# A change to a kernel

A Trainium2 kernel in Tile for eight cores. Each change is traced through the code before it is run; then its result is given, and at the end why.

## The inputs

From the reference program:

~~~python
D_MODEL = 1024
BATCH = 1
SEQ = 1024
DEPTH = 2
N_MIXERS = 2
N_LRU = (DEPTH + 1) // 2
N_FOX = DEPTH // 2
D_RNN = D_MODEL
LRU_BLOCKS = 16
LRU_BLOCK_DIM = D_RNN // LRU_BLOCKS
CONV_WIDTH = 4
LRU_C = 8.0
N_HEADS = 16
HEAD_DIM = D_MODEL // N_HEADS
Q_BLOCK = 128
D_FF = 4 * D_MODEL
EPS = 1e-6
NEG_INF = -1e30
kernel_name = "hawk_fox_interleaved_trunk"
_drawn_inputs = setup_float32
def setup_float32(seed: int = 0) -> dict:
    key = jax.random.key(0)
    ks = jax.random.split(key, 20)
    f32 = jnp.float32
    nrm = lambda k, shape, fan_in: jax.random.normal(k, shape, f32) * (fan_in ** -0.5)
    a0 = jax.random.uniform(ks[12], (N_LRU, D_RNN), f32, minval=0.9, maxval=0.999)
    return {
        "x": jax.random.normal(ks[0], (BATCH, SEQ, D_MODEL), f32),
        "mix_norm": 1.0 + 0.02 * jax.random.normal(ks[1], (DEPTH, D_MODEL), f32),
        "mlp_norm": 1.0 + 0.02 * jax.random.normal(ks[2], (DEPTH, D_MODEL), f32),
        "mlp_w1": nrm(ks[3], (DEPTH, D_MODEL, D_FF), D_MODEL),
        "mlp_w2": nrm(ks[4], (DEPTH, D_FF, D_MODEL), D_FF),
        "lru_w_in": nrm(ks[5], (N_LRU, D_MODEL, 2 * D_RNN), D_MODEL),
        "lru_conv_w": nrm(ks[6], (N_LRU, CONV_WIDTH, D_RNN), CONV_WIDTH),
        "lru_conv_b": 0.02 * jax.random.normal(ks[7], (N_LRU, D_RNN), f32),
        "lru_w_r": nrm(ks[8], (N_LRU, LRU_BLOCKS, LRU_BLOCK_DIM, LRU_BLOCK_DIM), LRU_BLOCK_DIM),
        "lru_b_r": 0.1 * jax.random.normal(ks[9], (N_LRU, LRU_BLOCKS, LRU_BLOCK_DIM), f32),
        "lru_w_i": nrm(ks[10], (N_LRU, LRU_BLOCKS, LRU_BLOCK_DIM, LRU_BLOCK_DIM), LRU_BLOCK_DIM),
        "lru_b_i": 0.1 * jax.random.normal(ks[11], (N_LRU, LRU_BLOCKS, LRU_BLOCK_DIM), f32),
        "lru_lambda": jnp.log(a0) - jnp.log1p(-a0),
        "lru_w_out": nrm(ks[13], (N_LRU, D_RNN, D_MODEL), D_RNN),
        "fox_w_in": nrm(ks[14], (N_FOX, D_MODEL, 3 * D_MODEL + N_HEADS), D_MODEL),
        "fox_b_f": jax.random.uniform(ks[15], (N_FOX, N_HEADS), f32, minval=1.0, maxval=6.0),
        "fox_q_gain": 1.0 + 0.02 * jax.random.normal(ks[16], (N_FOX, HEAD_DIM), f32),
        "fox_k_gain": 1.0 + 0.02 * jax.random.normal(ks[17], (N_FOX, HEAD_DIM), f32),
        "fox_w_out": nrm(ks[18], (N_FOX, D_MODEL, D_MODEL), D_MODEL),
    }
def setup_float32(seed=0):
    import zlib
    import numpy as np
    out = dict(_drawn_inputs(seed))
    spreads = {}
    factors = {'mix_norm': 4.195,
     'lru_b_r': 5.683,
     'lru_b_i': 3.745,
     'fox_q_gain': 8.0,
     'fox_k_gain': 8.0,
     'mlp_norm': 3.873}
    for name, (base, spread) in spreads.items():
        noise = np.random.default_rng([zlib.crc32(name.encode()), seed]).standard_normal(out[name].shape)
        drawn = base * np.exp(spread * noise) if base else spread * noise
        out[name] = __import__('jax').numpy.asarray(drawn.astype(out[name].dtype))
    for name, factor in factors.items():
        out[name] = (out[name] * factor).astype(out[name].dtype)
    return out
def setup_inputs():
    return {k: jnp.asarray(v).astype(jnp.bfloat16) for k, v in setup_float32(0).items()}
~~~

## The kernel

This version passes the check below. Lines that stand in the diff are not repeated here, as marked.

~~~python
import numpy as np
import ml_dtypes
import concourse.bass as bass
import concourse.tile as tile
from concourse import mybir
BF = mybir.dt.bfloat16
F32 = mybir.dt.float32
AF = mybir.ActivationFunctionType
OP = mybir.AluOpType
AX = mybir.AxisListType
P = 128
S = 1024
CHUNKS = ((0, 256), (256, 768), (768, 1024))
ALL8 = ("core_a", "core_b", "hbm")
GROUPS = [list(range(8))]
def input_shard_spec():
    return {
        "x": (None, None, ALL8),
        "mix_norm": (None, ALL8),
        "mlp_norm": (None, ALL8),
        "mlp_w1": (None, None, ALL8),
        "mlp_w2": (None, ALL8, None),
        "lru_conv_w": (None, None, ALL8),
        "lru_conv_b": (None, ALL8),
        "lru_w_r": (None, ALL8, None, None),
        "lru_b_r": (None, ALL8, None),
        "lru_w_i": (None, ALL8, None, None),
        "lru_b_i": (None, ALL8, None),
        "lru_lambda": (None, ALL8),
        "lru_w_out": (None, None, ALL8),
        "fox_b_f": (None, ALL8),
        "fox_w_out": (None, None, ALL8),
    }
def _consts():
    i = np.arange(P)
    ident = np.eye(P)
    blk = (i[:, None] // 64 == i[None, :] // 64).astype(np.float64)
    msk = np.where(i[None, :] > i[:, None], -1e30, 0.0)
    c = np.concatenate([ident, blk, msk], 1).astype(ml_dtypes.bfloat16)
    u = (i[:, None] <= i[None, :]).astype(np.float32)
    return c, u
def kernel(tc: tile.TileContext, ins: dict, outs: list) -> None:
    nc = tc.nc
    PE, V, A, G = nc.tensor, nc.vector, nc.scalar, nc.gpsimd
    out = outs[0][0]
    cdat, udat = _consts()
    cdram = nc.inline_tensor(cdat, name="cconst")
    udram = nc.inline_tensor(udat, name="uconst")
    x = ins["x"][0]
    with (
# ... lines 51 to 61 stand in the diff
            nc.sync.dma_start(out=xr[:, a:e, :], in_=xsrc[:, a:e, :])
        cc_t = wp.tile([P, 3 * P], BF, name="cc_t")
        nc.scalar.dma_start(out=cc_t[:], in_=cdram[:, :])
        ident, blkones, msk = cc_t[:, 0:P], cc_t[:, P:2 * P], cc_t[:, 2 * P:3 * P]
        vr0 = wp.tile([4, P], BF, name="vr0")
        G.dma_start(out=vr0[0:2, :], in_=ins["mix_norm"][:, :])
        G.dma_start(out=vr0[2:4, :], in_=ins["mlp_norm"][:, :])
        pid_s = nc.sync.partition_id()
        w_in = wp.tile([P, 8, 2, P], BF, name="w_in")
        wi = ins["lru_w_in"][0].rearrange("(k p) c -> p k c", p=P)
        nc.sync.dma_start(out=w_in[:, :, 1, :], in_=wi[:, :, bass.ds(pid_s * P + 1024, P)])
        nc.sync.dma_start(out=w_in[:, :, 0, :], in_=wi[:, :, bass.ds(pid_s * P, P)])
        vrow = wp.tile([32, P], BF, name="vrow")
        V.memset(vrow[:], 0.0)
        nc.sync.dma_start(out=vrow[0:4, :], in_=ins["lru_conv_w"][0])
        nc.sync.dma_start(out=vrow[4:5, :], in_=ins["lru_conv_b"][:, :])
        nc.sync.dma_start(out=vrow[5:6, :], in_=ins["lru_b_r"].rearrange("a b c -> a (b c)"))
        nc.sync.dma_start(out=vrow[6:7, :], in_=ins["lru_b_i"].rearrange("a b c -> a (b c)"))
        nc.sync.dma_start(out=vrow[7:8, :], in_=ins["lru_lambda"][:, :])
        for t in range(2):
            nc.sync.dma_start(out=vrow[8:9, t * 64:t * 64 + 64], in_=ins["fox_q_gain"][:, :])
            nc.sync.dma_start(out=vrow[9:10, t * 64:t * 64 + 64], in_=ins["fox_k_gain"][:, :])
        wri = wp.tile([P, 2, P], BF, name="wri")
        V.memset(wri[:], 0.0)
        for j, nm in enumerate(["lru_w_r", "lru_w_i"]):
            for t in range(2):
                G.dma_start(out=wri[t * 64:t * 64 + 64, j, t * 64:t * 64 + 64], in_=ins[nm][0, t])
        ut = wp.tile([P, P], F32, name="ut")
        bfb = wp.tile([P, 2], BF, name="bfb")
        lw_out = wp.tile([P, 8, P], BF, name="lw_out")
        w1 = [wp.tile([P, 8, 512], BF, name=f"w1_{l}") for l in range(2)]
        w2 = [wp.tile([P, 4, 1024], BF, name=f"w2_{l}") for l in range(2)]
        fq = wp.tile([P, 8, 2, P], BF, name="fq")
        fv = wp.tile([P, 8, 130], BF, name="fv")
        fw_out = wp.tile([P, 8, P], BF, name="fw_out")
        ut = wp.tile([P, P], F32, name="ut")
        bfb = wp.tile([P, 2], BF, name="bfb")
# ... lines 99 to 115 stand in the diff
            ld(ut[:], udram[:, :])
            ld(bfb[:], ins["fox_b_f"][0:1, :].to_broadcast((P, 2)))
# ... lines 118 to 132 stand in the diff
        V.memset(onec[:], 1.0)
        onesb = wp.tile([P, P], BF, name="onesb")
        V.memset(onesb[:], 1.0)
        onesf = wp.tile([P, P], F32, name="onesf")
        V.memset(onesf[:], 1.0)
        meanb = wp.tile([8, P], BF, name="meanb")
        V.memset(meanb[:], 2.0 ** -10)
        col = wp.tile([P, 16], F32, name="col")
        dcol = wp.tile([P, 8], F32, name="dcol")
        gcol = wp.tile([P, 4], F32, name="gcol")
        diag = wp.tile([P, 4, P], BF, name="diag")
        def cl(i):
            return col[:, i:i + 1]
        g_mix, g_mlp = [gcol[:, i:i + 1] for i in (0, 1)], [gcol[:, i:i + 1] for i in (2, 3)]
        convb = cl(4)
        br2, bi2, gq, gk = (dcol[:, i:i + 1] for i in range(4))
        Lh, nLh, L1 = (dcol[:, i:i + 1] for i in (5, 6, 7))
        def softplus_neg(dst, src, shape):
            n1 = ap.tile(shape, F32, tag="sp1", name="sp1")
            n2 = ap.tile(shape, F32, tag="sp2", name="sp2")
            V.tensor_scalar(out=n1[:], in0=src, scalar1=-1.0, scalar2=None, op0=OP.mult)
            V.tensor_tensor(out=n1[:], in0=n1[:], in1=src, op=OP.min)
            A.activation(out=n1[:], in_=n1[:], func=AF.Exp)
            A.activation(out=n1[:], in_=n1[:], func=AF.Ln, bias=onec[:])
            V.tensor_scalar(out=n2[:], in0=src, scalar1=0.0, scalar2=None, op0=OP.min)
            V.tensor_tensor(out=dst, in0=n1[:], in1=n2[:], op=OP.subtract)
        def params0():
            cps = mm_ps([P, 4], BF)
            PE.transpose(out=cps[:], in_=vr0[:], identity=ident[0:4, 0:4])
            V.tensor_copy(out=gcol[:], in_=cps[:])
        def params1():
            cps = mm_ps([P, 32], BF)
            PE.transpose(out=cps[:], in_=vrow[:], identity=ident[0:32, 0:32])
            V.tensor_copy(out=col[:], in_=cps[:, 0:16])
            for k in range(4):
                V.tensor_scalar(out=diag[:, k, :], in0=ident, scalar1=cl(k), scalar2=None, op0=OP.mult)
            V.tensor_scalar(out=dcol[:, 0:2], in0=col[:, 5:7], scalar1=0.5, scalar2=None, op0=OP.mult)
            V.tensor_scalar(out=dcol[:, 2:3], in0=cl(8), scalar1=125.0, scalar2=None, op0=OP.mult)
            V.tensor_scalar(out=dcol[:, 3:4], in0=cl(9), scalar1=1000.0, scalar2=None, op0=OP.mult)
            softplus_neg(dcol[:, 4:5], cl(7), [P, 1])
            V.tensor_scalar(out=dcol[:, 5:6], in0=dcol[:, 4:5], scalar1=-4.0, scalar2=None, op0=OP.mult)
            V.tensor_scalar(out=dcol[:, 6:7], in0=dcol[:, 4:5], scalar1=4.0, scalar2=None, op0=OP.mult)
            V.tensor_scalar(out=dcol[:, 7:8], in0=dcol[:, 4:5], scalar1=-8.0, scalar2=None, op0=OP.mult)
        bufY = bp.tile([P, 8, S], BF, name="bufY")
        bufX = bp.tile([P, 8, S], BF, name="bufX")
        bufG = bp.tile([P, 8, 8, P], BF, name="bufG")
        ssb = [bp.tile([8, S], BF, name=f"ssb{i}") for i in range(4)]
        res = bp.tile([P, S], F32, name="res")
        xb = bp.tile([P, 3 + S], BF, name="xb")
        hs = bp.tile([P, S], F32, name="hs")
        qA = bp.tile([P, S], BF, name="qA")
        qB = bp.tile([P, S], BF, name="qB")
        kA = bp.tile([P, S], BF, name="kA")
        kB = bp.tile([P, S], BF, name="kB")
# ... lines 187 to 207 stand in the diff
        ) as cc:
            sem_i = [0]
            def send(dst, src, acquire, **pat):
                sem = cc.sems[sem_i[0]]
                sem_i[0] += 1
                inc = cc.remote_dma_broadcast_einops(dst, src, remote_sem=sem, **pat)
                cc.wait_inc(sem, inc, acquire=[acquire])
            def allgather(buf, src, c):
                send(buf[:, :, csl(c)], src, buf[:, :, csl(c)], repeat="R p f -> S p R f")
            def send_xg(c, g):
                W = width(c)
# ... lines 219 to 228 stand in the diff
                PE.matmul(ps[:, 0:W], lhsT=onesb[:, 0:1], rhs=sq[:, 0:W], start=True, stop=True)
# ... lines 230 to 235 stand in the diff
                PE.matmul(pb[:, 0:W], lhsT=onesb[0:8, :], rhs=ssb[i][:, csl(c)], start=True, stop=True)
                r = ft()
                A.activation(out=r[:, 0:W], in_=pb[:, 0:W], func=AF.Ln, scale=1.0 / 1024, bias=epsc[:])
# ... lines 239 to 268 stand in the diff
                    PE.matmul(pb[:], lhsT=onesb[0:8, :], rhs=ssb[0][:, sl], start=True, stop=True)
                    A.activation(out=rb0[:, sl], in_=pb[:], func=AF.Ln, scale=1.0 / 1024, bias=epsc[:])
                    A.activation(out=rb0[:, sl], in_=rb0[:, sl], func=AF.Exp, scale=-0.5)
# ... lines 272 to 283 stand in the diff
                pc = mm_ps()
                for k in range(4):
                    PE.matmul(pc[:, 0:W], lhsT=diag[:, k, :], rhs=xb[:, a0 + k:a0 + k + W], start=k == 0, stop=k == 3)
                xct = ap.tile([P, 512], BF, tag="xc", name="xc")
                xc = xct[:, 0:W]
                V.tensor_scalar(out=xc, in0=pc[:, 0:W], scalar1=convb, scalar2=None, op0=OP.add)
                gate = ap.tile([P, 512], BF, tag="gate", name="gate")
                gate = gate[:, 0:W]
                gs = ft()[:, 0:W]
                V.tensor_tensor(out=gs, in0=pg[:, 0:W], in1=rb, op=OP.mult)
                pr = mm_ps()
# ... lines 295 to 346 stand in the diff
                                      start=m == 0, stop=m == 3)
                    if (s0 // n) % 2:
# ... lines 349 to 355 stand in the diff
                ps = mm_ps()
                for R in range(8):
                    PE.matmul(ps[:, 0:W], lhsT=ident, rhs=bufY[:, R, csl(c)], start=R == 0, stop=R == 7)
                V.tensor_tensor(out=ps[:, 0:W], in0=ps[:, 0:W], in1=r2, op=OP.mult)
# ... lines 360 to 367 stand in the diff
                nb, b0 = W // P, a0 // P
                pcol = mm_ps([P, 4])
                for j in range(nb):
# ... lines 371 to 378 stand in the diff
                    b = b0 + j
                    ps = mm_ps([P, 130])
                    for k in range(8):
                        PE.matmul(ps[:], lhsT=bufX[:, k, b * P:(b + 1) * P], rhs=fv[:, k, :], start=k == 0, stop=k == 7)
                    V.scalar_tensor_tensor(out=fl[:, :, j], in0=ps[:, P:P + 2], scalar=rc[:, j:j + 1],
                                           in1=bfb[:], op0=OP.mult, op1=OP.add)
                    V.tensor_scalar(out=vt[:, b, :].rearrange("p (t c) -> p t c", t=2)[:, :, 0:64],
                                    in0=ps[:, 0:P].rearrange("p (t c) -> p t c", t=2),
# ... lines 387 to 398 stand in the diff
                    rr = ft()[:, 0:W]
                    A.activation(out=rr, in_=p2[:, 0:W], func=AF.Ln, bias=epsc[:])
                    A.activation(out=rr, in_=rr, func=AF.Exp, scale=-0.5)
                    for t, lo in ((tA, 0), (tB, 64)):
# ... lines 403 to 408 stand in the diff
                pcum = mm_ps([P, 2, nb])
                PE.matmul(pcum[:], lhsT=ut[:], rhs=lf[:], start=True, stop=False)
                PE.matmul(pcum[:], lhsT=onesf[:], rhs=lfp[:, :, b0:b0 + nb], start=False, stop=True)
                csp = ap.tile([P, 2, nb, 4], BF, tag="csp", name="csp")
                cr = ap.tile([P, 2, nb], F32, tag="cr", name="cr")
                V.memset(csp[:, :, :, 0], 1.0)
                V.tensor_copy(out=csp[:, :, :, 1], in_=pcum[:])
                V.tensor_tensor(out=cr[:], in0=pcum[:], in1=csp[:, :, :, 1], op=OP.subtract)
# ... lines 417 to 422 stand in the diff
                        PE.transpose(out=pa[lo:lo + 4, j * P:(j + 1) * P], in_=csp[:, t, j, :], identity=ident)
                V.tensor_copy(out=kA[64:68, csl(c)], in_=pa[64:68, 0:W])
# ... lines 425 to 430 stand in the diff
                nb, b0 = W // P, a0 // P
                npc = (e0 + 511) // 512
# ... lines 433 to 440 stand in the diff
                        for pc, c0 in enumerate(range(0, n, 512)):
                            c1 = min(c0 + 512, n)
                            s = mm_ps()
                            d1 = min(c1, n - P)
                            if d1 > c0:
                                PE.matmul(s[:, 0:d1 - c0], lhsT=ql, rhs=k[0:K, c0:d1], start=True, stop=True)
                            if c1 == n:
                                sd = s[:, d1 - c0:n - c0]
                                PE.matmul(sd, lhsT=ql, rhs=k[0:K, n - P:n], start=True, stop=False)
# ... lines 450 to 469 stand in the diff
                    dg = kb >= b0
                    d0 = off + P if dg else off
                    for hp in range(0, 2, pair):
                        st = mm_ps([P, pair, W])
                        pT = ap.tile([P, pair, W], BF, tag="pT", bufs=4, name="pT")
                        for i, (q, k, K, lo, t) in enumerate(heads[hp:hp + pair]):
                            kk = k[0:K, kb * P:(kb + 1) * P]
                            if dg:
                                PE.matmul(st[:, i, off:off + P], lhsT=kk, rhs=q[0:K, q0:q0 + P], start=True, stop=False)
                                PE.matmul(st[:, i, off:off + P], lhsT=msk, rhs=ident, start=False, stop=True)
# ... lines 480 to 493 stand in the diff
                A.activation(out=rl[:, 0:W], in_=rl[:, 0:W], func=AF.Exp, scale=-1.0)
                o = ap.tile([P, 512], BF, tag="o", name="o")
# ... lines 496 to 507 stand in the diff
                xo = ap.tile([P, nb, P], BF, tag="xo", name="xo")
                V.tensor_copy(out=xo[:], in_=ps[:])
                gs = bufG[:, b0:b0 + nb, :, :]
# ... lines 511 to 517 stand in the diff
                lambda c: mix1_in(c),
                lambda c: fox_qkv(c),
                lambda c: attn(c),
                lambda c: proj(c, fw_out, g_mlp[1], 3),
# ... lines 522 to 530 stand in the diff
~~~

## The check

Each version is built for the chip and then run in the instruction-level simulator with its race detector on. The run must end, and the outputs must be finite and agree with the reference within bounds. A version can fail by a data race, a semaphore race, a deadlock, NaN or inf, wrong values, a read of memory that it has not written, or a refusal by the build. The simulator fills memory that was never written with NaN and refuses most reads of bytes that still belong to an earlier tile. Tile gives a tile its slot at its first write; tiles of one tag take their slots in the order in which the code first writes them, while other ready work may be reordered; a deadlock over slots is found when the kernel is built.

## Change 1, to the kernel above

~~~diff
--- before.py
+++ after.py
@@ -51,11 +51,11 @@
         tc.sbuf_pool(name="w", bufs=1) as wp,
         tc.sbuf_pool(name="big", bufs=1) as bp,
         tc.sbuf_pool(name="act", bufs=2) as ap,
-        tc.psum_pool(name="ps", bufs=6) as pp,
+        tc.psum_pool(name="ps", bufs=4) as pp,
         tc.psum_pool(name="ps2", bufs=1) as pp2,
     ):
-        def mm_ps(shape=None, dt=F32):
-            return pp.tile(shape or [P, 512], dt, tag="mm", name="mm")
+        def mm_ps(shape=None, dt=F32, tag="mm"):
+            return pp.tile(shape or [P, 512], dt, tag=tag, name="mm", bufs=2 if tag == "mlp" else 4)
         xr = bp.tile([P, 8, P], BF, name="xr")
         xsrc = x.rearrange("(b p) c -> p b c", p=P)
         for (a, e) in ((0, 2), (2, 8)):
@@ -99,17 +99,24 @@
         fw = ins["fox_w_in"][0].rearrange("(k p) c -> p k c", p=P)
         def ld(dst, src):
             nc.sync.dma_start(out=dst, in_=src)
+        def gate(ap_):
+            G.memset(ap_, 0.0)
         def load_lw():
+            gate(lw_out[0:1, 0, 0:1])
             ld(lw_out[:], ins["lru_w_out"][0].rearrange("(k p) c -> p k c", p=P))
         def load_w1(l):
             src = ins["mlp_w1"][l].rearrange("(k p) c -> p k c", p=P)
+            gate(w1[l][0:1, :, 0:1])
             for k in range(0, 8, 2):
                 ld(w1[l][:, k:k + 2, :], src[:, k:k + 2, :])
         def load_w2(l):
             src = ins["mlp_w2"][l].rearrange("(k p) c -> p k c", p=P)
+            gate(w2[l][0:1, :, 0:1])
             for k in range(4):
                 ld(w2[l][:, k, :], src[:, k, :])
         def load_fox():
+            gate(fv[0:1, 0, 0:1])
+            gate(fq[0:1, 0, :, 0:1])
             ld(fv[:, :, 0:P], fw[:, :, bass.ds(pid_s * P + 2048, P)])
             with nc.allow_non_contiguous_dma(reason="two forget columns"):
                 ld(fv[:, :, P:P + 2], fw[:, :, bass.ds(pid_s * 2 + 3072, 2)])
@@ -118,15 +125,17 @@
             for j in range(2):
                 ld(fq[:, :, j, :], fw[:, :, bass.ds(pid_s * P + 1024 * j, P)])
         def load_fw():
+            gate(fw_out[0:1, 0, 0:1])
             ld(fw_out[:], ins["fox_w_out"][0].rearrange("(k p) c -> p k c", p=P))
-        gates = {("lru", 0): [load_lw, lambda: load_w1(0)], ("lru", 1): [lambda: load_w2(0)],
-                 ("mlp0", 0): [load_fox], ("mlp0", 1): [load_fw, lambda: load_w1(1)],
-                 ("qkv", 0): [lambda: load_w2(1)]}
-        def gate_loads(key, inst):
+        gates = {("prep", 0): [load_lw, lambda: load_w1(0)], ("lru", 0): [lambda: load_w2(0)],
+                 ("proj1", 0): [load_fox], ("mlp0", 0): [load_fw, lambda: load_w1(1)],
+                 ("mix", 0): [lambda: load_w2(1)]}
+        def gate_loads(key):
             for f in gates.pop(key, []):
-                with tc.issue_after(inst.ins):
-                    f()
+                f()
         A.preload_act_table_set("natural_log_exp_and_others")
+        zt = wp.tile([P, 512], BF, name="zt")
+        V.memset(zt[:], 0.0)
         epsc = wp.tile([P, 1], F32, name="epsc")
         V.memset(epsc[:], 1e-6)
         onec = wp.tile([P, 1], F32, name="onec")
@@ -187,21 +196,25 @@
         vt = bp.tile([P, 8, 384], BF, name="vt")
         lfp = bp.tile([P, 2, 9], F32, name="lfp")
         def zero_init():
+            V.memset(lfp[:, :, 0:1], 0.0)
             V.memset(xb[:, 0:3], 0.0)
-            G.memset(vt[:], 1.0)
             for t in (qB, kB):
-                G.memset(t[0:64, :], 0.0)
+                V.memset(t[0:64, :], 0.0)
                 V.memset(t[0:4, :], 1.0)
             for t in (qA, kA):
+                V.memset(t[64:128, :], 0.0)
                 V.memset(t[64:68, :], 1.0)
-            V.memset(lfp[:, :, 0:1], 0.0)
+        def zero_init2():
+            G.memset(vt[:], 1.0)
+        def mmt(n, W):
+            return n * W * 0.263 / 512
         def csl(c):
             return slice(*CHUNKS[c])
         def width(c):
             return CHUNKS[c][1] - CHUNKS[c][0]
         def ft():
-            return ap.tile([P, 512], F32, tag="f", bufs=8, name="f")
-        with tc.collective(
+            return ap.tile([P, 512], F32, tag="f", bufs=10, name="f")
+        with tc.manual_schedule(), tc.collective(
             replica_groups=GROUPS,
             shared_outs=[b[:] for b in (bufY, bufX, bufG, *ssb)],
             sems=16 * len(CHUNKS),
@@ -219,10 +232,11 @@
                 xg = ap.tile([P, 512], BF, tag="xg", name="xg")
                 V.tensor_scalar(out=xg[:, 0:W], in0=res[:, csl(c)], scalar1=g, scalar2=None, op0=OP.mult)
                 allgather(bufX, xg[:, 0:W], c)
-            def send_x(i, c, g):
+            def send_x(i, c, g, pe):
                 W = width(c)
                 xn = res[:, csl(c)]
                 send_xg(c, g)
+                yield pe, 0.7 + 1.4 * W / 512
                 sq = ap.tile([P, 512], BF, tag="sq", name="sq")
                 A.activation(out=sq[:, 0:W], in_=xn, func=AF.Square)
                 ps = mm_ps([1, 512])
@@ -230,6 +244,7 @@
                 row = ap.tile([1, 512], BF, tag="row", name="row")
                 V.tensor_copy(out=row[:, 0:W], in_=ps[:, 0:W])
                 send(ssb[i][:, csl(c)], row[:, 0:W], ssb[i][:, csl(c)], repeat="R p f -> S (R p) f")
+                yield mmt(1, W), 1.6 + 2.0 * W / 512
             def rstd_bc(i, c, power):
                 W = width(c)
                 pb = mm_ps()
@@ -239,30 +254,46 @@
                 A.activation(out=r[:, 0:W], in_=r[:, 0:W], func=AF.Exp, scale=power)
                 return r[:, 0:W]
             rb0 = wp.tile([P, S], F32, name="rb0")
+            def warm(n):
+                pw = mm_ps(tag="mlp")
+                for _ in range(n):
+                    PE.matmul(pw[:], lhsT=zt[:, 0:P], rhs=zt[:], start=True, stop=True)
             def prep():
-                ssp = []
+                warm(5)
+                pt = mm_ps([P, S], BF)
+                for j in range(2):
+                    PE.transpose(out=pt[:, j * P:(j + 1) * P], in_=xr[:, j, :], identity=ident)
+                params0()
+                xg = [ap.tile([P, 512], BF, tag="xg0", bufs=3, name="xg0") for _ in CHUNKS]
+                def px(c):
+                    W = width(c)
+                    V.tensor_scalar(out=xg[c][:, 0:W], in0=pt[:, csl(c)], scalar1=g_mix[0], scalar2=None, op0=OP.mult)
+                    allgather(bufX, xg[c][:, 0:W], c)
+                px(0)
+                for j in range(2, 8):
+                    PE.transpose(out=pt[:, j * P:(j + 1) * P], in_=xr[:, j, :], identity=ident)
+                warm(2)
+                px(1)
+                sq = ap.tile([P, S], BF, tag="sq0", bufs=1, name="sq0")
+                pz = []
                 for i in range(2):
-                    ps = mm_ps([P, 512], BF)
-                    for j in range(4):
-                        PE.transpose(out=ps[:, j * P:(j + 1) * P], in_=xr[:, i * 4 + j, :], identity=ident)
                     sl = slice(i * 512, (i + 1) * 512)
-                    V.tensor_copy(out=res[:, sl], in_=ps[:])
-                    sq = ap.tile([P, 512], BF, tag="sq", name="sq")
-                    A.activation(out=sq[:], in_=res[:, sl], func=AF.Square)
-                    pz = mm_ps([1, 512])
-                    PE.matmul(pz[:], lhsT=onesb[:, 0:1], rhs=sq[:], start=True, stop=True)
-                    ssp.append(pz)
-                    if i == 0:
-                        params0()
-                        send_xg(0, g_mix[0])
+                    A.activation(out=sq[:, sl], in_=pt[:, sl], func=AF.Square)
+                    z = mm_ps([1, 512])
+                    PE.matmul(z[:], lhsT=onesb[:, 0:1], rhs=sq[:, sl], start=True, stop=True)
+                    pz.append(z)
+                    warm(2)
                 row = ap.tile([1, S], BF, tag="row0", bufs=1, name="row0")
-                for i in range(2):
-                    V.tensor_copy(out=row[:, i * 512:(i + 1) * 512], in_=ssp[i][:])
+                V.tensor_copy(out=row[:, 0:512], in_=pz[0][:])
+                A.copy(out=row[:, 512:1024], in_=pz[1][:])
                 send(ssb[0][:], row[:], ssb[0][:], repeat="R p f -> S (R p) f")
-                for c in range(1, len(CHUNKS)):
-                    send_xg(c, g_mix[0])
+                px(2)
+                V.tensor_copy(out=res[:, 0:512], in_=pt[:, 0:512])
+                A.copy(out=res[:, 512:1024], in_=pt[:, 512:1024])
+                gate_loads(("prep", 0))
                 params1()
-                zero_init()
+                warm(2)
+            def rb_all():
                 for i in range(2):
                     sl = slice(i * 512, (i + 1) * 512)
                     pb = mm_ps()
@@ -272,12 +303,15 @@
             def lru(c):
                 a0, e0 = CHUNKS[c]
                 W = e0 - a0
+                w = W / 512
                 px = mm_ps()
                 for k in range(8):
                     PE.matmul(px[:, 0:W], lhsT=w_in[:, k, 1, :], rhs=bufX[:, k, csl(c)], start=k == 0, stop=k == 7)
+                if c == 0:
+                    rb_all()
                 rb = rb0[:, csl(c)]
-                i = V.tensor_tensor(out=xb[:, 3 + a0:3 + e0], in0=px[:, 0:W], in1=rb, op=OP.mult)
-                gate_loads(("lru", c), i)
+                V.tensor_tensor(out=xb[:, 3 + a0:3 + e0], in0=px[:, 0:W], in1=rb, op=OP.mult)
+                yield mmt(8, W), 0.2 + 0.6 * (c == 0)
                 pg = mm_ps()
                 for k in range(8):
                     PE.matmul(pg[:, 0:W], lhsT=w_in[:, k, 0, :], rhs=bufX[:, k, csl(c)], start=k == 0, stop=k == 7)
@@ -295,52 +329,56 @@
                 PE.matmul(pr[:, 0:W], lhsT=wri[:, 0, :], rhs=xc, start=True, stop=True)
                 pi = mm_ps()
                 PE.matmul(pi[:, 0:W], lhsT=wri[:, 1, :], rhs=xc, start=True, stop=True)
+                yield mmt(14, W), 0.3
                 tr, ti, tt, a2, a, u = (ft()[:, 0:W] for _ in range(6))
                 A.activation(out=gate, in_=gs, func=AF.Gelu_apprx_tanh)
                 A.activation(out=tr, in_=pr[:, 0:W], func=AF.Tanh, scale=0.5, bias=br2)
                 A.activation(out=ti, in_=pi[:, 0:W], func=AF.Tanh, scale=0.5, bias=bi2)
-                last = A.activation(out=tt, in_=tr, func=AF.Tanh, scale=nLh, bias=nLh)
-                with tc.issue_after(last.ins):
-                    pre = A.preload_act_table_set("natural_log_exp_and_others")
-                with tc.issue_after(pre.ins):
-                    A.activation(out=a2, in_=tr, func=AF.Exp, scale=L1, bias=L1)
-                    A.activation(out=a, in_=tr, func=AF.Exp, scale=Lh, bias=Lh)
-                    V.scalar_tensor_tensor(out=u, in0=ti, scalar=1.0, in1=xc, op0=OP.add, op1=OP.mult)
-                    V.scalar_tensor_tensor(out=a2, in0=a2, scalar=1.0, in1=tt, op0=OP.add, op1=OP.mult)
-                    V.tensor_scalar(out=a2, in0=a2, scalar1=1e-19, scalar2=None, op0=OP.max)
-                    A.activation(out=a2, in_=a2, func=AF.Ln)
-                    A.activation(out=a2, in_=a2, func=AF.Exp, scale=0.5)
+                A.activation(out=tt, in_=tr, func=AF.Tanh, scale=nLh, bias=nLh)
+                V.scalar_tensor_tensor(out=u, in0=ti, scalar=1.0, in1=xc, op0=OP.add, op1=OP.mult)
+                yield 0, 1.6 + 2 * w
+                A.preload_act_table_set("natural_log_exp_and_others")
+                A.activation(out=a2, in_=tr, func=AF.Exp, scale=L1, bias=L1)
+                V.scalar_tensor_tensor(out=a2, in0=a2, scalar=1.0, in1=tt, op0=OP.add, op1=OP.mult)
+                V.tensor_scalar(out=a2, in0=a2, scalar1=1e-19, scalar2=None, op0=OP.max)
+                A.activation(out=a, in_=tr, func=AF.Exp, scale=Lh, bias=Lh)
+                A.activation(out=a2, in_=a2, func=AF.Ln)
+                A.activation(out=a2, in_=a2, func=AF.Exp, scale=0.5)
+                yield 0, 1.6 + 2.5 * w
                 V.scalar_tensor_tensor(out=u, in0=u, scalar=0.5, in1=a2, op0=OP.mult, op1=OP.mult)
                 V.tensor_tensor_scan(out=hs[:, csl(c)], data0=a, data1=u,
                                      initial=0.0 if c == 0 else hs[:, a0 - 1:a0], op0=OP.mult, op1=OP.add)
                 y = ap.tile([P, 512], BF, tag="y", name="y")
                 V.tensor_tensor(out=y[:, 0:W], in0=gate, in1=hs[:, csl(c)], op=OP.mult)
                 allgather(bufY, y[:, 0:W], c)
+                gate_loads(("lru", c))
+                yield 0, 2.6 + 5.0 * w
             def proj(c, w, g, ssi):
                 W = width(c)
                 ps = mm_ps()
                 for k in range(8):
                     PE.matmul(ps[:, 0:W], lhsT=w[:, k, :], rhs=bufY[:, k, csl(c)], start=k == 0, stop=k == 7)
                 V.tensor_tensor(out=res[:, csl(c)], in0=ps[:, 0:W], in1=res[:, csl(c)], op=OP.add)
-                send_x(ssi, c, g)
+                yield from send_x(ssi, c, g, mmt(8, W))
+                gate_loads((f"proj{ssi}", c))
             def mlp(l, c):
                 W = width(c)
                 n = 512 // W
-                hid = ap.tile([P, 4, 512], BF, tag="hid", name="hid")
+                hid = ap.tile([P, 4, W], BF, tag=f"hid{W}", bufs=1, name="hid")
                 for m0 in range(0, 4, n):
-                    ps = mm_ps([P, n, W])
+                    ps = mm_ps([P, n, W], tag="mlp")
                     for m in range(n):
                         for k in range(8):
                             PE.matmul(ps[:, m, :], lhsT=w1[l][:, k, (m0 + m) * P:(m0 + m + 1) * P],
                                       rhs=bufX[:, k, csl(c)], start=k == 0, stop=k == 7)
                     r = ap.tile([P, n, W], BF, tag="relu", name="relu")
-                    i = A.activation(out=r[:], in_=ps[:], func=AF.Square)
-                    gate_loads((f"mlp{l}", c), i)
+                    A.activation(out=r[:], in_=ps[:], func=AF.Square)
                     V.scalar_tensor_tensor(out=hid[:, m0:m0 + n, 0:W], in0=ps[:], scalar=0.0, in1=r[:],
                                            op0=OP.is_gt, op1=OP.mult)
-                rs = ap.tile([P, 8, 512], BF, tag="rs", name="rs")
+                    yield mmt(8, 512), 1.0 * (m0 + n == 4)
+                rs = ap.tile([P, 8, W], BF, tag=f"rs{W}", bufs=1, name="rs")
                 for s0 in range(0, 8, n):
-                    ps = mm_ps([P, n, W])
+                    ps = mm_ps([P, n, W], tag="mlp")
                     for s in range(n):
                         for m in range(4):
                             PE.matmul(ps[:, s, :], lhsT=w2[l][:, m, (s0 + s) * P:(s0 + s + 1) * P], rhs=hid[:, m, 0:W],
@@ -349,7 +387,11 @@
                         A.copy(out=rs[:, s0:s0 + n, 0:W], in_=ps[:])
                     else:
                         V.tensor_copy(out=rs[:, s0:s0 + n, 0:W], in_=ps[:])
+                    if s0 + n < 8:
+                        yield mmt(4, 512), 0
                 send(bufY[:, :, csl(c)], rs[:, :, 0:W], bufY[:, :, csl(c)], rearrange="R p S f -> S p R f")
+                gate_loads((f"mlp{l}", c))
+                yield mmt(4, 512), 2.6 + 4.0 * W / 512
             def mlp_sum(l, c, out_ap, ssi):
                 W = width(c)
                 r2 = rstd_bc(ssi, c, -1.0)
@@ -360,8 +402,9 @@
                 V.tensor_tensor(out=out_ap, in0=ps[:, 0:W], in1=res[:, csl(c)], op=OP.add)
             def mix1_in(c):
                 mlp_sum(0, c, res[:, csl(c)], 1)
-                send_x(2, c, g_mix[1])
-            heads = ((qA, kA, 68, 64, 0), (qB, kB, P, 0, 1))
+                yield from send_x(2, c, g_mix[1], mmt(9, width(c)))
+                gate_loads(("mix", c))
+            heads = ((qA, kA, P, 64, 0), (qB, kB, P, 0, 1))
             def fox_qkv(c):
                 a0, e0 = CHUNKS[c]
                 W = e0 - a0
@@ -371,8 +414,7 @@
                     PE.matmul(pcol[:, j:j + 1], lhsT=ssb[2][:, (b0 + j) * P:(b0 + j + 1) * P],
                               rhs=onesb[0:8, 0:1], start=True, stop=True)
                 rc = ap.tile([P, 4], F32, tag="rc", name="rc")
-                i = A.activation(out=rc[:, 0:nb], in_=pcol[:, 0:nb], func=AF.Ln, scale=1.0 / 1024, bias=epsc[:])
-                gate_loads(("qkv", c), i)
+                A.activation(out=rc[:, 0:nb], in_=pcol[:, 0:nb], func=AF.Ln, scale=1.0 / 1024, bias=epsc[:])
                 A.activation(out=rc[:, 0:nb], in_=rc[:, 0:nb], func=AF.Exp, scale=-0.5)
                 fl = ap.tile([P, 2, nb], F32, tag="fl", name="fl")
                 for j in range(nb):
@@ -387,12 +429,14 @@
                                     scalar1=rc[:, j:j + 1], scalar2=None, op0=OP.mult)
                 lf = ap.tile([P, 2, nb], F32, tag="lf", name="lf")
                 softplus_neg(lf[:], fl[:], [P, 2, nb])
+                yield nb * 0.6, 0
                 for j, (tA, tB, gc) in enumerate(((qA, qB, gq), (kA, kB, gk))):
                     ps = mm_ps()
                     for k in range(8):
                         PE.matmul(ps[:, 0:W], lhsT=fq[:, k, j, :], rhs=bufX[:, k, csl(c)], start=k == 0, stop=k == 7)
                     sq = ap.tile([P, 512], BF, tag="sq", name="sq")
                     A.activation(out=sq[:, 0:W], in_=ps[:, 0:W], func=AF.Square, scale=125.0)
+                    yield mmt(8, W), 0.4 + W / 1024
                     p2 = mm_ps()
                     PE.matmul(p2[:, 0:W], lhsT=blkones, rhs=sq[:, 0:W], start=True, stop=False)
                     PE.matmul(p2[:, 0:W], lhsT=meanb[:], rhs=ssb[2][:, csl(c)], start=False, stop=True)
@@ -403,6 +447,7 @@
                         V.scalar_tensor_tensor(out=t[lo:lo + 64, csl(c)], in0=ps[lo:lo + 64, 0:W],
                                                scalar=gc[lo:lo + 64, :], in1=rr[lo:lo + 64, :],
                                                op0=OP.mult, op1=OP.mult)
+                    yield mmt(2, W), 0
                 for j in range(nb):
                     b = b0 + j
                     V.tensor_tensor(out=lfp[:, :, b + 1:b + 2], in0=lfp[:, :, b:b + 1], in1=lf[:, :, j:j + 1], op=OP.add)
@@ -417,6 +462,7 @@
                 V.tensor_copy(out=csp[:, :, :, 2], in_=cr[:])
                 V.tensor_tensor(out=cr[:], in0=cr[:], in1=csp[:, :, :, 2], op=OP.subtract)
                 V.tensor_copy(out=csp[:, :, :, 3], in_=cr[:])
+                yield 0.1, 1.2
                 pa = mm_ps([P, 512], BF)
                 for t, lo in ((0, 64), (1, 0)):
                     for j in range(nb):
@@ -425,6 +471,7 @@
                 V.tensor_copy(out=kB[0:4, csl(c)], in_=pa[0:4, 0:W])
                 V.memset(qA[64:65, csl(c)], 0.0)
                 V.memset(qB[0:1, csl(c)], 0.0)
+                yield nb * 0.3, 1.0
             def attn(c):
                 a0, e0 = CHUNKS[c]
                 W = e0 - a0
@@ -433,8 +480,8 @@
                 nm = ap.tile([P, 2, nb, npc], F32, tag="nm", name="nm")
                 if npc > 1:
                     V.memset(nm[:], 3e38)
-                for (q, k, K, lo, t) in heads:
-                    for j in range(nb):
+                for j in range(nb):
+                    for (q, k, K, lo, t) in heads:
                         b = b0 + j
                         n = (b + 1) * P
                         ql = q[0:K, b * P:(b + 1) * P]
@@ -450,20 +497,37 @@
                                 PE.matmul(sd, lhsT=ident, rhs=msk, start=False, stop=True)
                             V.tensor_reduce(out=nm[:, t, j, pc:pc + 1], in_=s[:, 0:c1 - c0], axis=AX.X, op=OP.max,
                                             negate=True)
+                        yield 0.07 * (b + 2), 0.08 * b
                 negm = ap.tile([P, 2, nb], BF, tag="negm", name="negm")
                 if npc > 1:
                     V.tensor_reduce(out=negm[:], in_=nm[:], axis=AX.X, op=OP.min)
                 else:
                     V.tensor_copy(out=negm[:], in_=nm[:, :, :, 0])
+                yield 0, 0.8
                 pa = mm_ps([P, 512], BF)
                 for (q, k, K, lo, t) in heads:
                     for j in range(nb):
                         PE.transpose(out=pa[lo:lo + 1, j * P:(j + 1) * P], in_=negm[:, t, j:j + 1], identity=ident)
                 V.tensor_copy(out=qA[64:65, csl(c)], in_=pa[64:65, 0:W])
                 A.copy(out=qB[0:1, csl(c)], in_=pa[0:1, 0:W])
+                yield 0.2 * nb, 0.4 + W / 1000
                 po = [pp2.tile([P, 512], F32, tag=f"O{t}", name=f"O{t}") for t in range(2)]
                 nk = e0 // P
                 pair = 2 if W <= 256 else 1
+                LOOK = 2
+                def pv(kb, hp, pT):
+                    off = max(kb * P, a0) - a0
+                    dg = kb >= b0
+                    d0 = off + P if dg else off
+                    for i, (q, k, K, lo, t) in enumerate(heads[hp:hp + pair]):
+                        vl = vt[:, kb, t * P:(t + 1) * P]
+                        if dg:
+                            PE.matmul(po[t][:, off:off + P], lhsT=vl, rhs=pT[:, i, off:off + P], start=kb == 0,
+                                      stop=True, skip_group_check=True)
+                        if d0 < W:
+                            PE.matmul(po[t][:, d0:W], lhsT=vl, rhs=pT[:, i, d0:W], start=kb == 0, stop=False,
+                                      skip_group_check=True)
+                pend = []
                 for kb in range(nk):
                     q0 = max(kb * P, a0)
                     off = q0 - a0
@@ -480,14 +544,13 @@
                             if d0 < W:
                                 PE.matmul(st[:, i, d0:W], lhsT=kk, rhs=q[0:K, a0 + d0:e0], start=True, stop=True)
                         A.activation(out=pT[:, :, off:W], in_=st[:, :, off:W], func=AF.Exp)
-                        for i, (q, k, K, lo, t) in enumerate(heads[hp:hp + pair]):
-                            vl = vt[:, kb, t * P:(t + 1) * P]
-                            if dg:
-                                PE.matmul(po[t][:, off:off + P], lhsT=vl, rhs=pT[:, i, off:off + P], start=kb == 0,
-                                          stop=True, skip_group_check=True)
-                            if d0 < W:
-                                PE.matmul(po[t][:, d0:W], lhsT=vl, rhs=pT[:, i, d0:W], start=kb == 0, stop=False,
-                                          skip_group_check=True)
+                        pend.append((kb, hp, pT))
+                        if len(pend) > LOOK:
+                            pv(*pend.pop(0))
+                        yield mmt(2, 2 * (W - off) if pair == 2 else W - off), 0.1
+                while pend:
+                    pv(*pend.pop(0))
+                    yield mmt(1, W), 0.2
                 rl = ft()
                 A.activation(out=rl[0:64, 0:W], in_=po[0][64:128, 0:W], func=AF.Ln)
                 A.activation(out=rl[64:128, 0:W], in_=po[1][0:64, 0:W], func=AF.Ln)
@@ -496,12 +559,14 @@
                 V.tensor_tensor(out=o[0:64, 0:W], in0=po[0][0:64, 0:W], in1=rl[0:64, 0:W], op=OP.mult)
                 V.tensor_tensor(out=o[64:128, 0:W], in0=po[1][64:128, 0:W], in1=rl[64:128, 0:W], op=OP.mult)
                 allgather(bufY, o[:, 0:W], c)
+                yield 0, 2.6 + 6.0 * W / 512
             def finish(c):
                 a0, e0 = CHUNKS[c]
                 W = e0 - a0
                 nb, b0 = W // P, a0 // P
                 xf = ap.tile([P, 512], BF, tag="xf", name="xf")
                 mlp_sum(1, c, xf[:, 0:W], 3)
+                yield mmt(9, W), 0.8 + 1.2 * W / 512
                 ps = mm_ps([P, nb, P], BF)
                 for j in range(nb):
                     PE.transpose(out=ps[:, j, :], in_=xf[:, j * P:(j + 1) * P], identity=ident)
@@ -511,7 +576,9 @@
                 send(gs, xo[:], gs, repeat="R p j c -> S p j R c")
                 nc.sync.dma_start(out=out.rearrange("(b p) c -> p b c", p=P)[:, b0:b0 + nb, :],
                                   in_=gs.rearrange("p j r c -> p j (r c)"))
-            stages = [
+                yield 0.3, 0
+            names = ["lru", "projL", "mlp0", "mix", "qkv", "attn", "projF", "mlp1", "fin"]
+            runs = [
                 lambda c: lru(c),
                 lambda c: proj(c, lw_out, g_mlp[0], 1),
                 lambda c: mlp(0, c),
@@ -522,9 +589,40 @@
                 lambda c: mlp(1, c),
                 lambda c: finish(c),
             ]
-            rank = [2, 0, 4, 0, 2, 3, 0, 4, 0]
-            nch = len(CHUNKS)
+            nst, nch = len(runs), len(CHUNKS)
+            zero_init()
             prep()
-            order = sorted((s + c, rank[s], c, s) for c in range(nch) for s in range(len(stages)))
-            for _, _, c, s in order:
-                stages[s](c)
+            zero_init2()
+            state = [dict(s=0, g=runs[0](c), u=0, ready=0.0) for c in range(nch)]
+            def allowed(c):
+                if c == 0 or state[c]["s"] >= nst:
+                    return state[c]["s"] < nst
+                me, pr = state[c], state[c - 1]
+                if names[me["s"]] == "lru":
+                    return pr["s"] > 0 or pr["u"] > me["u"]
+                if names[me["s"]] in ("qkv", "attn"):
+                    return pr["s"] > names.index("qkv")
+                return True
+            t = 0.0
+            while any(st["s"] < nst for st in state):
+                cand = [c for c in range(nch) if allowed(c)]
+                ready = [c for c in cand if state[c]["ready"] <= t]
+                if not ready:
+                    t1 = min(state[c]["ready"] for c in cand)
+                    if t1 - t > 1.2:
+                        warm(int((t1 - t - 0.6) / 0.43))
+                    t = t1
+                    continue
+                c = min(ready, key=lambda c: (names[state[c]["s"]][:3] == "mlp", state[c]["s"], c))
+                st = state[c]
+                try:
+                    pe, lat = next(st["g"])
+                except StopIteration:
+                    st["s"] += 1
+                    st["u"] = 0
+                    if st["s"] < nst:
+                        st["g"] = runs[st["s"]](c)
+                    continue
+                st["u"] += 1
+                t += pe
+                st["ready"] = t + lat
~~~

### Trace

1. The hunks, in order.
 - Pools: the `ps` default goes 6 to 4. `mm_ps` gains a tag; "mlp" has 2 slots, "mm" has 4.
 - Loads: `gate` does a small `G.memset` on `lw_out`, `w1`, `w2`, `fv`, `fq`, `fw_out` before the DMAs. `gates` is rekeyed and `issue_after` goes. `zt` is new.
 - `zero_init` moves to V, zeroes `qA`/`kA` rows 64:128, and is split. Tag "f" goes 8 to 10. `tc.manual_schedule()` wraps the collective.
 - `send_x`, `lru`, `proj`, `mlp`, `mix1_in`, `fox_qkv`, `attn`, `finish` become generators. `prep` is rewritten around one PSUM tile `pt`, with `warm` matmuls.
 - `hid`/`rs` get per-width tags with one buffer. `heads` has K=P for head A.
 - `attn` delays the PV matmuls with `pend`, LOOK=2.
 - The driver interleaves the three chunks by modelled time.

2. PSUM: 4 "mm" + 2 "mlp" + `O0` + `O1` = 8 banks, as many as the chip has. `pt` is 1024 bf16, 2048 bytes, one bank. In `prep` the "mm" order is `pt`, `cps`, z, z, `cps`; the fifth takes `pt`'s slot after the two `res` copies, which are written before `params1()`. This closes.

3. SBUF growth in bytes per partition: "f" +4096, `xg0` +3072, `sq0` +2048, `zt` +1024; `hid` 8192 to 6144, `rs` 16384 to 12288. The net is +4096. The full total is not formed here.

4. Does head A with K=P read unwritten rows? `V.memset(t[64:128, :], 0.0)` then `V.memset(t[64:68, :], 1.0)` covers rows 64 to 127, and q/k fill 0:64. Rows 68:128 contribute zero times zero. Closed by `zero_init()` before `prep()`.

5. Are the weights loaded before use? `w1[0]` and `lw_out` come in `prep`; `w2[0]` in lru of chunk 0, before its last yield. `fq`/`fv` come when proj1 of chunk 0 ends, and later chunks need `pr["s"] > names.index("qkv")`. `fw_out` and `w1[1]` come with mlp0 of chunk 0, `w2[1]` at the end of its mix. Each precedes its reader. The gating memset bytes lie inside the later DMA's bytes, so Tile orders them. Inside `lru` the name `gate` is local; the loaders see the function.

6. PV order: `pend` is first-in first-out, so `start=kb == 0` is still the first write of each `po` column within a chunk. What remains is interleaving, and for this the driver must be run. The steps are (pe, lat), with chunk widths 256, 512, 256.

7. Driver, lru. c0 runs step 1 to t=1.05; c1 step 1 to 3.15; c0 step 2 to 4.99; c1 step 2 to 8.67. c0 step 3 is issued at 8.67; c2 step 1 ends at 9.72; c1 step 3 is issued at 9.72; c2 step 2 ends at 11.76; c0 step 4 is issued at 11.76; c2 step 3 at 12.06. c0 step 5 comes only at 14.61, because step 4 has lat 2.85.
 Tag "gate" has the pool's 2 slots. The tile is first written in step 3 by the Gelu and last read in step 5 by `in0=gate`. At 12.06 both slots belong to c0 and c1.
 So c2's Gelu on A waits for c0's `y` on V. Ahead of that `y` in V's written order stands c2's `u`, which reads `ti`, written on A after the Gelu. As written, this is a cycle: A Gelu(c2), V `y`(c0), V `u`(c2), A `ti`(c2), A Gelu(c2). Lifting `y`(c0) ahead of `u`(c2) would break it, as c0's step 4 is already issued. Whether `tc.manual_schedule()` permits that is not shown.

8. Tag "f" over the same stretch: `ti` dies in step 3 once `u` is made, so each chunk keeps tr, tt, u and then a2, a, u. At 12.06 there are 3 + 3 for c0 and c1 plus 4 being made for c2, which is exactly 10. That closes.

9. Driver, later. c0 issues its final attn step at 73.69, and c1 enters qkv at about 79.5. So chunk 0's `po` is read before chunk 1 has any. c2 finishes mix at 84.60 but waits for c1 to leave qkv, which happens at 93.82.
 From then c2's qkv (stage 4) outranks c1's attn (stage 5), and c1 advances only in c2's latencies. At 104.87 c2 enters attn while c1 has done four of its eight score steps. Nothing stops it: the rule for "attn" asks only that the previous chunk be past qkv.

10. Both attns then alternate. c1 issues transposes to 111.35 and kb=0, hp=0 at 112.97; c2 issues transposes at 113.23. c1 issues kb=0, hp=1 at 113.63 and kb=1, hp=0 at 113.99; the latter pops its first `pv`, so `O0` is c1's. c2 issues kb=0 at 114.29; c1 kb=1, hp=1 at 114.82; c2 kb=1 at 115.08; c1 kb=2, hp=0 at 115.61; c2 kb=2 at about 115.87. By now c2's `pend` has three entries, so `pv(*pend.pop(0))` writes c2's `po[0]`.

11. Who frees `O0`? The pool has `bufs=1` for each O tag. c1's `po` is last read by its Ln and multiply after kb=5, and at 115.87 c1 still has kb=2, hp=1 through kb=5 plus two drains to issue. c2's first PV therefore waits for reads that depend on PE matmuls written after it. In written PE order this is a cycle.

12. Could reordering rescue that one? Tag "pT" has 4 slots, first written in code order. After c2's kb=2 come c1 kb=2, hp=1, then c2 kb=3, then c1 kb=3, hp=0. c2's tiles for kb=0, 1, 2 and 3 can be released only by c2's PVs, all held behind `O0`. They fill the four slots, so c1's kb=3, hp=0 tile has none. c1 then cannot finish its PVs, `O0` is never released, and c2's PVs never run. This cycle stands whatever ready work is moved, since the first writes of one tag keep their order.

13. Does a timing slip avoid step 12? The times are Python constants, so the emitted order is fixed when the kernel is built. c1 has nine PV pops left when c2's first is written, so rounding does not matter.

14. Remaining places. "mm" in lru: c0 holds `pr`, `pi` across a yield while c1's `pg`, `pc` retire and its `pr`, `pi` come, 4 live at most; c0's step 3 frees two before c2 needs them. `hid`/`rs`: c0 and c2 share width 256, but c0 ends mlp0 before c2 starts it. `warm` writes a tile that nothing reads, and its inputs come from `V.memset(zt[:], 0.0)`.

15. Weighing. No unwritten read, illegal operand or wrong start flag was found. The Trainium skill's page on PSUM lets matmuls complete in program order, so a PE instruction waiting on a later one never clears. The first fault met is the third "gate" tile in lru, certain if written order is kept. The overlap of chunks 1 and 2 in `attn` over `O0`/`O1` and "pT" is a cycle even with reordering. The forecast is a slot deadlock, likely reported when the kernel is built.

Verdict before the run: it deadlocks (chance of passing: 6 in 100).

### Result

The version deadlocked.

~~~text
concourse.bass_interp.DeadlockException: Deadlock detected!
Tile gate_407 (needed by I-427, InstActivation from kernel.py::334) is waiting for a slot of tag 'gate' (without tag= or offset=, a tile's tag is its name) of pool 'act' (bufs=2); all of that tag's slots are held by gate_329, gate_352.
If the tiles on a line above must be live at the same time, raise bufs= for their tag or give some of them another tag.
Core 0, ins I-428, InstActivation from kernel.py::335 deadlocked waiting for instruction I-427, InstActivation from kernel.py::334 to start in instruction I-428
Core 0, ins I-429, InstActivation from kernel.py::336 deadlocked waiting for instruction I-428, InstActivation from kernel.py::335 to start in instruction I-429
Core 0, ins I-430, InstActivation from kernel.py::337 deadlocked waiting for instruction I-428, InstActivation from kernel.py::335 to complete in instruction I-430
Core 0, ins I-430, InstActivation from kernel.py::337 deadlocked waiting for instruction I-429, InstActivation from kernel.py::336 to start in instruction I-430
Core 0, ins I-431, InstTensorScalarPtr from kernel.py::338 deadlocked waiting for instruction I-429, InstActivation from kernel.py::336 to complete in instruction I-431
Core 0, ins I-431, InstTensorScalarPtr from kernel.py::338 deadlocked waiting for instruction I-430, InstActivation from kernel.py::337 to start in instruction I-431
Core 0, ins I-434, InstLoadActFuncSet from kernel.py::340 deadlocked waiting for instruction I-430, InstActivation from kernel.py::337 to start in instruction I-434
Core 0, ins I-435, InstActivation from kernel.py::341 deadlocked waiting for instruction I-431, InstTensorScalarPtr from kernel.py::338 to start in instruction I-435
Core 0, ins I-435, InstActivation from kernel.py::341 deadlocked waiting for instruction I-434, InstLoadActFuncSet from kernel.py::340 to start in instruction I-435
Core 0, ins I-436, InstTensorScalarPtr from kernel.py::342 deadlocked wa
~~~

## Trying a fix

Step 7 found it: gate_407 is chunk 2's tile, gate_329 and gate_352 those of chunks 0 and 1, with bufs=2, and I-427 is the Gelu. A third slot is needed; the idle `xg0` tag has three. Steps 10 to 12 name a second cycle, mended too.

~~~diff
--- before.py
+++ after.py
@@ -322,5 +322,5 @@
                 xc = xct[:, 0:W]
                 V.tensor_scalar(out=xc, in0=pc[:, 0:W], scalar1=convb, scalar2=None, op0=OP.add)
-                gate = ap.tile([P, 512], BF, tag="gate", name="gate")
+                gate = ap.tile([P, 512], BF, tag="xg0", bufs=3, name="gate")
                 gate = gate[:, 0:W]
                 gs = ft()[:, 0:W]
@@ -602,5 +602,5 @@
                     return pr["s"] > 0 or pr["u"] > me["u"]
                 if names[me["s"]] in ("qkv", "attn"):
-                    return pr["s"] > names.index("qkv")
+                    return pr["s"] > me["s"]
                 return True
             t = 0.0
~~~

Three gate tiles then fit, each after a `prep` send has let its slot go, and SBUF falls by 2048 bytes per partition. Chunk 2 enters `attn` only after chunk 1 leaves it, so `O0`, `O1` and the four `pT` slots serve one chunk. The recount finds "f" at ten live, "mm" at four, and `hid256` free before its next chunk. The risk left lies in faults that this deadlock hid. Chance of passing: 80 in 100.

The patched version passed the check.

The run confirms the pair of hunks, not either alone; the patched version was not run on a chip. Slots borrowed from `xg0` cure the "gate" fault, with all three chunks still interleaved in `lru`. The `attn` hunk adds more order than the cycle needs: it also holds back chunk 2's score steps, giving up their overlap with chunk 1's `attn`. A guard before chunk 2's first `pT` write would keep it.

## Why change 1 failed

The rule that decides is that a tile is not placed until a slot of its tag is released; the message states it. Before change 1 each `lru(c)` was written out to its end before the next began, so every `gate` was read for the last time before a later chunk's was written. In the failing version the releasing `y` stands on V behind work of the chunk that waits for the slot.

On a chip. The build stops while the instructions are being ordered, so no program exists and nothing reaches a chip.

The trace in hindsight. The forecast of a slot deadlock was right, and step 7 decided it: its times recount to 8.68, 9.73, 12.07 and 14.62. Step 10's times are false: it charges each of chunk 1's `kb` steps 0.263, where `mmt(2, W - off)` with 512 columns gives 0.526. From step 10's own start the later times shift, but the order it lists stays the same.

Step 7 left open whether `tc.manual_schedule()` lets `y` move ahead; the waits of I-428 to I-431 on earlier instructions to start make kept order likely. Step 2's "takes `pt`'s slot" is a guess, since the first `cps` is freed too. Step 8 omits chunk 2's `gs`, but the Gelu frees it before `tr`, so 10 stands.

Steps 9 to 12 name a second cycle, over `O0` and "pT". No run showed it, since the first deadlock came earlier. The patched version lacks it: `pr["s"] > me["s"]` keeps chunk 2 out of `attn` until chunk 1 has left.

To carry over. When straight-line stages become interleaved generators, run the driver by hand and, for each tag, count the tiles written but not yet last read across yields. Compare that with its `bufs`, and check whether the releasing read is issued behind work that needs the slot.
